# A change to a kernel

A Trainium2 kernel in raw Bass. Each change is traced through the code before it is run; then its result is given, and at the end why.

## The inputs

From the reference program:

~~~python
D_MODEL = 1024
BATCH = 1
SEQ = 256
DEPTH = 1
A_HEADS = 4
A_HEAD_DIM = 128
A_WIDTH = A_HEADS * A_HEAD_DIM
A_CHUNK = 128
B_WIDTH = 512
B_KERNEL = 31
C_HEADS = 8
C_NOPE = 64
C_ROPE = 32
C_QK_DIM = C_NOPE + C_ROPE
C_VDIM = 64
C_Q_RANK = 384
C_KV_RANK = 256
Q_BLOCK = 128
ROPE_THETA = 10000.0
N_BRANCHES = 3
N_EXPERTS = 16
EXPERT_FF = 1536
CAPACITY_FACTOR = 2
EPS = 1e-6
IN_SIZES = (
    A_WIDTH,
    A_WIDTH,
    A_WIDTH,
    A_WIDTH,
    4 * A_HEADS,
    2 * B_WIDTH,
    C_Q_RANK,
    C_KV_RANK,
    C_ROPE,
    N_BRANCHES * D_MODEL,
)
IN_WIDTH = int(sum(IN_SIZES))
IN_OFFSETS = tuple(int(o) for o in np.cumsum(IN_SIZES)[:-1])
GDN_HEADS = 4
GDN_DK = 128
GDN_DV = 128
HG_HEADS = 4
HG_DK = 128
HG_DV = 128
GDN_QK = GDN_HEADS * GDN_DK
GDN_V = GDN_HEADS * GDN_DV
HG_K = HG_HEADS * HG_DK
HG_V = HG_HEADS * HG_DV
D_MIX = GDN_V + HG_V
D_IN = 2 * GDN_QK + 2 * GDN_V + 2 * GDN_HEADS + 2 * HG_K + 2 * HG_V
CONV_K = 4
CHUNK = 64
N_EXPERTS_2 = 64
TOP_K = 8
def setup_inputs(seed=0):
    out = dict(first_inputs(seed))
    for name, value in second_inputs(seed + 1).items():
        if name != "x":
            out[name + "_2"] = value
    return out
def setup_inputs(seed=0):
    import zlib
    import numpy as np
    out = dict(_drawn_inputs(seed))
    spreads = {}
    factors = {'conv_ln_b': 8.355,
     'cq_norm_g': 6.627,
     'ckv_norm_g': 3.955,
     'q_norm_g': 7.836,
     'k_norm_g': 4.671,
     'norm1_w_2': 3.488,
     'gdn_norm_w_2': 23.901,
     'hg_lb_2': 4.297,
     'hg_norm_w_2': 21.193,
     'final_norm_w_2': 8.706,
     'a_norm_g': 7.57,
     'conv_b': 5.151,
     'conv_ln_g': 8.0,
     'ffn_norm_g': 5.501,
     'norm2_w_2': 7.29,
     'router_bias_2': 5.324}
    for name, (base, spread) in spreads.items():
        noise = np.random.default_rng([zlib.crc32(name.encode()), seed]).standard_normal(out[name].shape)
        drawn = base * np.exp(spread * noise) if base else spread * noise
        out[name] = __import__('jax').numpy.asarray(drawn.astype(out[name].dtype))
    for name, factor in factors.items():
        out[name] = (out[name] * factor).astype(out[name].dtype)
    return out
~~~

## The kernel

This version passes the check below. Parts that the changes do not touch are left out, as marked.

~~~python
from contextlib import ExitStack
import numpy as np
import concourse.bass as bass
from concourse import mybir
from concourse.alu_op_type import AluOpType as ALU
F32 = mybir.dt.float32
F32R = mybir.dt.float32r
ACT = mybir.ActivationFunctionType
AX = mybir.AxisListType
P = 128
S = 256
TT = S // P
D = 1024
KD = D // P
EPS = 1e-6
PC = 2048
SLOTS = 12
N_MIX1, MIX1_SLOTS = 57, 9
# ... lines 19 to 23 left out
def slot_of(n):
    if n < N_MIX1:
        return n % MIX1_SLOTS
# ... lines 27 to 29 left out
def landings(n):
    if n < N_MIX1:
        return n // MIX1_SLOTS + 1
    if n in ASIDE:
        return EXTRA
    return sum(1 for i in range(N_MIX1) if i % MIX1_SLOTS == slot_of(n)) + in_ring(n) // SLOTS + 1
# ... lines 36 to 49 left out
LEVELS = 7
WIDTHS = [P // 2] * 4 + [P // 4] * 8
N_EXPERT_SLOTS = 8 * len(WIDTHS)
KNOWN = [8, 32, N_EXPERT_SLOTS]
# ... lines 54 to 59 stand in the diff
    wide = [(P // 2, [2 * i, 2 * i + 1]) for i in range(16)]
    mixed = [(P // 4, [32 + 2 * i, 33 + 2 * i, 64 + 2 * i, 65 + 2 * i]) for i in range(16)]
# ... lines 62 to 70 left out
    return sum(2 * len(s) for _, s in GROUPS[:g + 2]) + sum(len(s) for _, s in GROUPS[:g + 1])
N_PIECES = 41 + 24 + 18 * E1 + 21 + 3
# ... lines 73 to 80 stand in the diff
        out[name] = (at, at + n)
        at += n
# ... lines 83 to 88 stand in the diff
        def sb(name, cols):
            return ctx.enter_context(nc.sbuf_tensor(name, [P, cols], F32))
        sems = {}
        def sem(name):
            if name not in sems:
                sems[name] = ctx.enter_context(nc.semaphore(name))
            return sems[name]
# ... lines 96 to 100 left out
        x_t = sb("x_t", TT * D).ap().rearrange("p (t d) -> p t d", t=TT)
        xn_t = sb("xn_t", TT * D).ap().rearrange("p (t d) -> p t d", t=TT)
        xnT = sb("xnT", KD * S).ap().rearrange("p (k s) -> p k s", k=KD)
        vec = sb("vec", VN).ap()
        cst = sb("cst", CN_ALL).ap()
        gmod = sb("gmod", 2 * D).ap()
# ... lines 107 to 113 left out
        def C(name, a=0, b=None):
            lo, hi = COFF[name]
            return cst[:, lo + a:(hi if b is None else lo + b)]
        ident, ones, tri = C("ident"), C("ones"), C("tri")
# ... lines 118 to 135 left out
        sq_sum = small[:, 0:2]
        rstd = small[:, 2:4]
# ... lines 138 to 152 left out
        class Steps:
            def __init__(self, eng, s):
                self.eng, self.s, self.n = eng, s, 0
            def mark(self, ins):
                ins.then_inc(self.s, 1)
                self.n += 1
                return self.n
            def settle(self, n=None):
                self.eng.wait_ge(self.s, self.n if n is None else n)
            def link(self, ins):
                self.mark(ins)
# ... lines 164 to 170 stand in the diff
        uc = cols(gmod, 0, 4, S)
# ... lines 172 to 207 left out
        part_high = [ring_r[MIX1_SLOTS + i].ap() for i in range(3)]
# ... lines 209 to 216 left out
        def branch_gate(i, j):
            return ring[MIX1_SLOTS + i].ap()[:, 512 * j:512 * (j + 1)]
# ... lines 219 to 222 left out
        ada_parts = gmod[:, D:2 * D]
        quarters = small[:, 248:249]
        ones_row = C("ones", 0, 1).to_broadcast([P, S])
# ... lines 226 to 249 left out
        xn_high, xn_low = (cols(work_r, w0 + 76 + TT * D * i, TT, D) for i in range(2))
        w0 += 76 + 2 * TT * D
# ... lines 252 to 259 left out
        z_gate = cols(flat, 0, TT, D)
        o_t = cols(turnedT, 0, TT, D)
# ... lines 262 to 294 left out
        x_high, x_low = (cols(work_r, TT * D * i, TT, D) for i in range(2))
        w0 = 2 * TT * D
# ... lines 297 to 311 left out
        y_high, y_low = work_r[:, w0:w0 + D], work_r[:, w0 + D:w0 + 2 * D]
        w0 += 2 * D
# ... lines 314 to 336 left out
        finw = gmod[:, 0:D]
# ... lines 338 to 346 left out
        def _(pe):
# ... lines 348 to 370 left out
            def turn(name, blocks, readers=1):
                ps = fill(name, readers)
                for i, (src, n) in enumerate(blocks):
                    m = src.shape[1]
                    last = pe.transpose(ps[0:m, i * n:(i + 1) * n], src, ident[0:n, 0:n])
# ... lines 376 to 408 left out
            def half_of(name, b):
# ... lines 410 to 413 left out
                                     start=(k == 0), stop=(k == KD - 1))
# ... lines 415 to 422 stand in the diff
                if meanwhile:
                    meanwhile()
                pe.wait_ge(sem("xnT_ready"), 4 * n)
# ... lines 426 to 487 left out
            def turn_modulation(n):
                for q in (2 * n, 2 * n + 1):
                    pe.wait_ge(*was_emptied(f"ada_parts{q}"))
                ps = fill(f"mod{n}")
                for c in range(8):
# ... lines 493 to 500 stand in the diff
                last = pe.matmul(ps[:, 0:S], w[:, k, 0:P], xnT[:, k, :], start=(k == 0), stop=(k == KD - 1))
# ... lines 502 to 508 left out
            for i, n in enumerate((256, 256, 160)):
                token_major(f"lat{i}", n)
                if i == 0:
                    turn_modulation(0)
                if i == 1:
                    modulate()
            for i in range(5, 9):
# ... lines 516 to 518 left out
                if i == 6:
                    turn_modulation(1)
            for i in range(4):
# ... lines 522 to 524 left out
                if i == 1:
                    turn_modulation(2)
# ... lines 527 to 532 left out
            turn_modulation(3)
# ... lines 534 to 543 left out
            for t in range(TT):
                for half in range(2):
                    ps = fill(f"ukv{t}{half}")
                    for k in range(2):
                        last = pe.matmul(ps, cT[:, 3 + k, t * P:(t + 1) * P],
# ... lines 549 to 555 stand in the diff
            complete(last, "conv_sum")
# ... lines 557 to 563 stand in the diff
            half_of("g11", 0)
            pe.wait_ge(sem("headsT_ready"), 4)
# ... lines 566 to 570 left out
            for j in range(4):
                last = pe.matmul(ps[:, 0:S], ones, usq[:, j, :], start=(j == 0), stop=(j == 3))
# ... lines 573 to 583 left out
            for i, r in enumerate((2, 4)):
                for t in range(TT):
                    last = pe.transpose(ps[:, (2 * i + t) * 64:(2 * i + t + 1) * 64],
                                        rows[r][:, t * P:(t + 1) * P], ident[0:64, 0:64])
            complete(last, "gate_cols")
            for h in range(AH):
                ps = fill(f"negA{h}")
                for d in range(2):
                    last = pe.matmul(ps[:, d * S:(d + 1) * S],
                                     ident[0:64, 32 * d + h:32 * d + h + 1].to_broadcast([64, P]),
# ... lines 594 to 606 left out
            def branch(i, src):
                for j in range(4):
# ... lines 609 to 613 left out
                            last = pe.matmul(ps[:, b * S:(b + 1) * S], w[:, k, b * P:(b + 1) * P],
                                             src[:, k, :], start=(k == 0), stop=(k == 3))
# ... lines 616 to 625 stand in the diff
            project("wo", merged_high, merged_low, [wo_high[q % 2] for q in range(4)], lambda q: f"merged{q}")
            for t in range(TT):
                pe.wait_ge(sem("x_updated"), t + 1)
                for half in range(2):
                    turn(f"xU{t}{half}", [(x_t[:, t, (4 * half + i) * P:(4 * half + i + 1) * P], P)
# ... lines 631 to 705 left out
            def turn_hidden(it, e, j):
# ... lines 707 to 709 left out
                for c in range(4):
                    last = pe.transpose(bank[7][:, 3 * CAP * c:3 * CAP * (c + 1)],
                                        hid1[j % 2][:, c * P:(c + 1) * P], ident[0:3 * CAP, 0:3 * CAP])
# ... lines 713 to 757 left out
            group1(e1_groups - 1, True)
# ... lines 759 to 765 stand in the diff
                last = pe.matmul(ps[0:64, 0:S], w[:, k, 0:64], xnT[:, k, :], start=(k == 0), stop=(k == KD - 1))
# ... lines 767 to 800 left out
            for i, r in enumerate((2, 0)):
                for t in range(TT):
                    last = pe.transpose(ps[:, (2 * i + t) * GH:(2 * i + t + 1) * GH],
                                        grow[r][:, t * P:(t + 1) * P], ident[0:GH, 0:GH])
# ... lines 805 to 815 left out
            for h in range(GH):
                ps = fill(f"bc{h}")
                for i, r in enumerate((2, 0)):
                    last = pe.matmul(ps[:, i * S:(i + 1) * S], ident[0:GH, h:h + 1].to_broadcast([GH, P]),
# ... lines 820 to 822 left out
            for i in range(4):
                ps = fill(f"l2{i}")
                for b in range(2):
                    last = pe.matmul(ps[:, b * S:(b + 1) * S], ones, qk_ss[:, 2 * i + b, :],
# ... lines 827 to 844 left out
            turn_modulation(5)
# ... lines 846 to 848 left out
            for n in range(1, LEVELS):
# ... lines 850 to 860 left out
                for half in range(2):
                    pe.wait_ge(sem("X_ready"), 2 * (n - 1) + half + 1)
                    pe.wait_ge(sem("U_ready"), 2 * n + half - 1 if n > 1 else half + 1)
                    if n < LEVELS - 1:
# ... lines 865 to 912 left out
            pe.wait_ge(sem("U_ready"), 2 * LEVELS)
# ... lines 914 to 941 left out
            for g in range(4):
                ps = fill(f"gate_rows{g}")
                for i in range(4):
                    j = 32 + 4 * g + i
                    last = pe.matmul(ps[:, i * P:(i + 1) * P], modc[:, j:j + 1].to_broadcast([P, P]), ident,
# ... lines 947 to 949 left out
            for t in range(TT):
                for n in range(2):
# ... lines 952 to 956 left out
                        release(last, "wp11")
# ... lines 958 to 964 stand in the diff
                last = pe.matmul(ps[E2 * j:E2 * (j + 1), 0:S], V("router2", k * E2, (k + 1) * E2), xnT[:, k, :],
# ... lines 966 to 979 left out
            for part in range(2):
# ... lines 981 to 989 left out
                if part == 0:
                    pe.wait_ge(sem("routed"), ROUTED["mask"])
                    for t in range(TT):
                        last = pe.matmul(T_BANK[:, 0:E2], ones, mask2[:, t, :], start=(t == 0), stop=(t == TT - 1))
                    last.then_inc(sem("tabled"), 1)
                    for t in range(TT):
                        last = pe.transpose(G_BANK[0:E2, t * P:(t + 1) * P], mask2[:, t, :], ident)
                    last.then_inc(sem("tabled"), 1)
            pe.wait_ge(sem("routed"), ROUTED["gates"])
            for t in range(TT):
                last = pe.transpose(G_BANK[0:E2, S + t * P:S + (t + 1) * P], chosen[:, t, :], ident)
            last.then_inc(sem("tabled"), 1)
            pe.wait_ge(sem("routed"), ROUTED["keys"])
            for t in range(TT):
                pe.wait_ge(sem("hidden2_ready"), t + 1)
                for f in range(2):
                    last = pe.transpose(T_BANK[:, t * DE + f * P:t * DE + (f + 1) * P],
                                        hid2[t][:, f * P:(f + 1) * P], ident)
            last.then_inc(sem("turned2"), TT)
            w = cols(next_piece(first2 + 2), 0, 2, D)
# ... lines 1010 to 1045 left out
            def turn_weighted(g):
                pe.wait_ge(sem("weighted2_ready"), g + 1)
                for t in range(TT):
                    last = pe.transpose(T_BANK[:, S + t * P:S + (t + 1) * P], weighted2[g % 2][:, t, :], ident)
# ... lines 1050 to 1064 left out
            def down2(g, half):
                width, slots = GROUPS[g]
                w = [cols(next_piece(n), 0, 2, D) for n in downs[g]]
# ... lines 1068 to 1091 left out
            for g in range(N_GROUPS + 1):
# ... lines 1093 to 1105 left out
                if g < N_GROUPS:
# ... lines 1107 to 1110 left out
                    for f in range(2):
                        last = pe.transpose(T_BANK[:, f * P:(f + 1) * P], hid2[g % 2][:, f * P:(f + 1) * P], ident)
# ... lines 1113 to 1121 left out
                if g:
                    scatter(g - 1)
# ... lines 1124 to 1130 stand in the diff
                return act.activation(out_, out_, ACT.Exp, scale=-0.5)
            def square_sums(n, updates=0):
                for t in range(TT):
                    if updates:
                        act.wait_ge(sem("x_updated"), TT * (updates - 1) + t + 1)
                    steps.mark(act.activation(xn_t[:, t, :], x_t[:, t, :], ACT.Square,
                                              accum_out=sq_sum[:, t:t + 1]))
                steps.settle()
                inverse_root(rstd, sq_sum, D).then_inc(sem("rstd_ready"), 1)
# ... lines 1140 to 1147 left out
            def read_gate(i, j):
# ... lines 1149 to 1155 stand in the diff
                if i < len(by_parts):
# ... lines 1157 to 1184 left out
            for t in range(TT):
                for i, (a, b) in enumerate(((0, CQR), (CQR, CQR + CKR))):
                    steps.mark(act.activation(junk[:, 0:b - a], c_t[:, t, a:b], ACT.Square,
                                              accum_out=ss_c[:, 2 * i + t:2 * i + t + 1]))
# ... lines 1189 to 1216 left out
            steps.mark(inverse_root(rs_c[:, 0:2], ss_c[:, 0:2], CQR))
            steps.mark(inverse_root(rs_c[:, 2:4], ss_c[:, 2:4], CKR))
# ... lines 1219 to 1253 left out
            act.activation(qk_sq, qk_t, ACT.Square).then_inc(sem("heads_squared"), 1)
            act.wait_ge(sem("head_sums"), 1)
            inverse_root(qkrs, qkss, CQK).then_inc(sem("head_rstd"), 1)
# ... lines 1257 to 1270 left out
            def probabilities(h):
                act.wait_ge(sem("score_max"), h + 1)
                for t in range(TT):
                    i = 2 * h + t
                    ins = act.activation(prob[h % 2][:, t, :], held(f"sc{h}")[:, t * S:(t + 1) * S],
                                         ACT.Exp, scale=CQK ** -0.5, bias=smax[:, i:i + 1],
                                         accum_out=ssum[:, i:i + 1])
# ... lines 1278 to 1288 left out
            act.activation(usq, uc, ACT.Square).then_inc(sem("conv_squared"), 1)
            read_gate(1, 1)
            for h in range(CH):
# ... lines 1292 to 1295 left out
                if h == 0:
                    act.wait_ge(*full("conv_var"))
                    steps.link(act.activation(usq[:, 0, :], held("conv_var")[:, 0:S], ACT.Ln, scale=1.0 / BW,
                                              bias=C("eps")))
                    steps.link(act.activation(usq[:, 0, :], usq[:, 0, :], ACT.Exp, scale=-0.5))
# ... lines 1301 to 1322 left out
            inverse_root(hrs, hss, AD).then_inc(sem("memory_rstd"), 1)
            act.preload_act_table_set("sigmoid_and_others")
            act.wait_ge(sem("conv_affine"), 1)
            act.activation(usq, uc, ACT.Sigmoid).then_inc(sem("conv_sig"), 1)
            for i in (2, 1, 0):
# ... lines 1328 to 1332 left out
                early = ring[MIX1_SLOTS + i].ap()[:, 0:(1536 if i == 2 else PC)]
# ... lines 1334 to 1356 left out
            inverse_root(rstd, sq_sum, D).then_inc(sem("rstd_ready"), 1)
            act.wait_ge(sem("rstd_ready"), 2)
            def tokens_high(t):
                act.activation(xn_high[:, t, :], x_t[:, t, :], ACT.Copy,
                               scale=rstd[:, t:t + 1]).then_inc(sem("xn_high_ready"), 1)
            act.wait_ge(sem("logits_shifted"), 1)
            for t in range(TT):
                steps.mark(act.activation(aff[:, t, :], held("router")[:, t * E1:(t + 1) * E1], ACT.Exp,
                                          scale=rstd[:, t:t + 1], bias=neg_max[:, t:t + 1],
                                          accum_out=sm1[:, t:t + 1]))
# ... lines 1367 to 1417 left out
            def modulated_rest(name):
                shift = modc[:, 0:8] if name == "xV" else modc[:, 16:24]
                act.wait_ge(sem("scales_ready"), 1 if name == "xV" else 2)
# ... lines 1421 to 1432 left out
            square_sums(3)
            for q in (8, 9):
                read_parts(q)
            modulated_rest("xV")
# ... lines 1437 to 1505 left out
            act.activation(wide(qk_ss), wide(qkv)[:, 0:8 * S], ACT.Square).then_inc(sem("qk_squared"), 1)
# ... lines 1507 to 1520 left out
            for i in range(4):
                v = wide(qk_ss)[:, 512 * i:512 * (i + 1)]
                put(f"l2{i}", v, func=ACT.Ln, bias=C("eps"))
# ... lines 1524 to 1541 left out
            for n in range(1, LEVELS):
# ... lines 1543 to 1547 left out
                if n == 1:
                    for t in range(TT):
                        steps.mark(act.activation(wide(iB)[:, 512 * t:512 * (t + 1)], o_hh[:, t, :],
                                                  ACT.Square, accum_out=oss[:, 8 + t:9 + t]))
                    steps.settle()
                    inverse_root(ors[:, 8:10], oss[:, 8:10], HH * P).then_inc(sem("o_rstd"), 1)
# ... lines 1554 to 1572 left out
            for t in range(TT):
                put(f"oA{t}", o_t[:, t, 0:512])
                for h in range(GH):
                    steps.mark(act.activation(wide(hq)[:, h * P:(h + 1) * P], o_t[:, t, h * P:(h + 1) * P],
                                              ACT.Square, accum_out=oss[:, 4 * t + h:4 * t + h + 1]))
                steps.settle()
                inverse_root(ors[:, 4 * t:4 * t + 4], oss[:, 4 * t:4 * t + 4], P).then_inc(sem("o_rstd"), 1)
# ... lines 1580 to 1583 left out
                               ACT.Copy).then_inc(emptied(f"gate_rows{g}"), 1)
            square_sums(4, updates=2)
# ... lines 1586 to 1592 stand in the diff
                           ACT.Sigmoid).then_inc(emptied("router2"), 1)
            act.wait_ge(*was_emptied("router2"))
# ... lines 1595 to 1614 left out
            def gates_of(g):
                act.activation(gate_junk, T_BANK[:, S:2 * S], ACT.Copy,
                               accum_out=place_gate[:, g:g + 1]).then_inc(sem("place_gate_ready"), 1)
# ... lines 1618 to 1647 left out
            for t in range(TT):
                act.wait_ge(sem("x_updated"), 2 * TT + t + 1)
                steps.link(act.activation(xn_t[:, t, :], x_t[:, t, :], ACT.Square,
                                          accum_out=sq_sum[:, t:t + 1]))
                inverse_root(rstd[:, t:t + 1], sq_sum[:, t:t + 1], D).then_inc(sem("rstd_ready"), 1)
        @block.vector
        def _(dve):
            steps = Steps(dve, sem("vector_steps"))
            tt, ts, stt = dve.tensor_tensor, dve.tensor_scalar, dve.scalar_tensor_tensor
            steps.mark(dve.memset(u_pad, 0.0))
            steps.mark(dve.memset(v_ext[:, :, :, AD:AD + 1], 1.0))
# ... lines 1659 to 1671 stand in the diff
                        dve.wait_ge(*full(f"{name}{t}{hk}"))
# ... lines 1673 to 1678 left out
            read_turned("xT", V("mix_g"))
            dve.wait_ge(sem("c_sig"), 1)
            tt(cact, cact, V("c"), ALU.mult).then_inc(sem("c_ready"), 1)
            by_32 = ident.rearrange("p (a b) -> p a b", b=32)[:, :, 0]
# ... lines 1683 to 1693 left out
            steps.mark(ts(rows[0], ga[0:64, 0:S], V("b_i")[0:64], None, ALU.add))
            steps.link(ts(rows[1], ga[64:128, 0:S], V("b_f")[0:64], None, ALU.add))
# ... lines 1696 to 1706 left out
            def convolve_taps(first, last):
                for k, j in ((i // 4, i % 4) for i in range(first, last)):
                    tap = V("conv_w", 31 * j + k, 31 * j + k + 1)
                    if k == 0:
                        ins = ts(uc[:, j, :], u_pad[:, j, 0:S], tap, V("conv_b", j, j + 1), ALU.mult, ALU.add)
                    else:
                        steps.settle(taps[j])
                        ins = stt(uc[:, j, :], u_pad[:, j, k:k + S], tap, uc[:, j, :], ALU.mult, ALU.add)
# ... lines 1715 to 1718 left out
                mix_rest(7 + i)
# ... lines 1720 to 1726 stand in the diff
                    steps.link(tt(cT[:, a:a + n, t * P:(t + 1) * P], cols(held(name), 0, n, P),
# ... lines 1728 to 1746 left out
            steps.link(ts(rows[3], rows[3], -1.0, None, ALU.mult))
# ... lines 1748 to 1757 left out
                    steps.mark(tt(v, v, repeated(V(g), CH), ALU.mult))
# ... lines 1759 to 1764 stand in the diff
                    steps.mark(tt(o, a, b, ALU.mult))
                steps.settle()
# ... lines 1767 to 1773 stand in the diff
                               ALU.mult, ALU.add))
# ... lines 1775 to 1777 left out
            def conv_affine():
                dve.wait_ge(sem("conv_rstd"), 1)
                steps.link(tt(uc, uc, usq[:, 0:1, :].to_broadcast([P, 4, S]), ALU.mult))
                for j in range(4):
                    steps.mark(ts(uc[:, j, :], uc[:, j, :], V("ln_g", j, j + 1), V("ln_b", j, j + 1),
# ... lines 1783 to 1785 left out
            def score_max(h):
# ... lines 1787 to 1789 left out
                ts(smax[:, 2 * h:2 * h + 2], smax[:, 2 * h:2 * h + 2], -CQK ** -0.5, None,
# ... lines 1791 to 1812 left out
            def combine(h):
                for d in range(2):
# ... lines 1815 to 1822 left out
                    for t in range(TT):
                        if d == 0:
                            ins = ts(h_t[:, t, h, :], m[:, t, 0:AD], den[:, t:t + 1], None, ALU.mult)
# ... lines 1826 to 1831 left out
            for h in range(AH + 1):
                if h < AH:
# ... lines 1834 to 1836 left out
                    for d, kt, q, a, b in areas:
                        steps.mark(ts(warg[h % 2][:, a:b], held(f"negA{h}")[:, d * S + q:d * S + q + b - a],
# ... lines 1839 to 1844 left out
                    steps.link(tt(warg[h % 2], warg[h % 2], C("mmask"), ALU.mult))
# ... lines 1846 to 1865 left out
            for i in range(2):
# ... lines 1867 to 1875 stand in the diff
                              spread(V("a_g"), P), ALU.mult))
# ... lines 1877 to 1890 left out
            steps.mark(dve.tensor_reduce(by_expert, ident.rearrange("p (j e) -> p e j", e=32)[:, 0:E1, :], AX.X,
# ... lines 1892 to 1911 left out
            for t in range(TT):
                for n in range(2):
                    dve.wait_ge(*full(f"wo{t}{n}"))
                    v = x_t[:, t, n * 512:(n + 1) * 512]
# ... lines 1916 to 1918 left out
            for t, half in ((0, 1), (1, 0)):
                dve.wait_ge(*full(f"xU{t}{half}"))
                steps.link(dve.tensor_copy(xnT[:, 4 * half:4 * half + 4, t * P:(t + 1) * P],
# ... lines 1922 to 1928 stand in the diff
            lg = held("router")[:, 0:TT * E1].rearrange("p (t e) -> p t e", t=TT)
            steps.link(dve.tensor_reduce(mx1, lg, AX.X, ALU.max))
            dve.wait_ge(sem("rstd_ready"), 2)
            steps.link(stt(neg_max, mx1, -1.0, rstd, ALU.mult, ALU.mult))
            dve.nop().then_inc(sem("logits_shifted"), 1)
            def tokens_low(t):
                dve.wait_ge(sem("xn_high_ready"), t + 1)
                stt(xn_low[:, t, :], x_t[:, t, :], rstd[:, t:t + 1], xn_high[:, t, :], ALU.mult,
# ... lines 1937 to 1947 left out
            steps.link(ts(affw, affw, 0.0, None, ALU.is_lt))
# ... lines 1949 to 1953 left out
            def onehot_of1(first, last):
                for t in range(TT):
                    oh = onehot[:, t, first * CAP:last * CAP].rearrange("p (e c) -> p e c", c=CAP)
                    steps.mark(tt(oh, repeated(C("iota"), last - first), spread(slot_t[:, t, first:last], CAP),
# ... lines 1958 to 1963 left out
            for k in range(KD):
                dve.wait_ge(*full(f"xg_first{k}"))
                steps.link(ts(xg_first[:, k, :], held(f"xg_first{k}")[:, 0:P], V("ffn_g", k, k + 1), None, ALU.mult))
# ... lines 1967 to 1985 left out
            def add_back(it):
                for i in range(4):
                    t, half = divmod(i, 2)
                    dve.wait_ge(sem("scattered"), it * 4 + (i + 2))
                    v = x_t[:, t, half * 512:(half + 1) * 512]
                    tt(v, v, bank[6 + i % 2], ALU.add).then_inc(sem("scatter_read"), 1)
            hidden_of(0, 0)
            for k in range(0, KD, 2):
                dve.wait_ge(*full(f"xg{k}"))
                steps.link(ts(xg_rest[:, k, :], held(f"xg{k}")[:, 0:3 * P], V("ffn_g", k, k + 1), None, ALU.mult))
# ... lines 1996 to 2009 left out
            def read_modulated(name, weight, shift, scale):
# ... lines 2011 to 2019 left out
                dve.wait_ge(sem("xnT_ready"), 12 if name == "xV" else 16)
# ... lines 2021 to 2027 left out
            read_modulated("xV", V("n1w"), modc[:, 0:8], modc[:, 8:16])
# ... lines 2029 to 2034 left out
            ts(oml, lb, -1.0, 1.0, ALU.mult, ALU.add).then_inc(sem("oml_ready"), 1)
# ... lines 2036 to 2040 left out
            for h in range(HH):
                v = hk[:, 2 * h:2 * h + 2, :]
                steps.mark(ts(v, v, oml[:, h:h + 1], None, ALU.mult))
# ... lines 2044 to 2055 left out
            steps.link(ts(grow[1], grow[1], nexpa, -1.0, ALU.mult, ALU.mult))
# ... lines 2057 to 2079 left out
            def add_level(n):
                for i in range(2):
                    dve.wait_ge(*full(f"hl{n}{i}"))
                    at = AT[:, 4 * i:4 * i + 4, :]
                    mask = ident if n == 0 else C("levels", (n - 2) * P, (n - 1) * P)
# ... lines 2085 to 2089 left out
            def convolve(pair):
                dve.wait_ge(*was_emptied(f"S{pair + 5}"))
                marks = [0] * 2
                for k in range(CONV2):
                    for i, j in enumerate((2 * pair, 2 * pair + 1)):
                        tap = V("conv2_w", CONV2 * j + k, CONV2 * j + k + 1)
                        if k == 0:
                            ins = ts(qkv[:, j, :], pad2[:, j, 0:S], tap, None, ALU.mult)
# ... lines 2098 to 2165 left out
            for i in range(2):
                h4 = slice(4 * i, 4 * i + 4)
                steps.settle()
                tt(Ui[:, h4, :], repeated(ident, 4), Lm[:, h4, :], ALU.subtract).then_inc(sem("U_ready"), 1)
# ... lines 2170 to 2285 left out
            ts(wide(mask2), wide(chosen), -2e30, None, ALU.is_lt).then_inc(sem("routed"), 1)
# ... lines 2287 to 2290 left out
            for t in range(TT):
                steps.mark(ts(chosen[:, t, :], chosen[:, t, :], wsum[:, t:t + 1], ROUTE_SCALE, ALU.mult,
# ... lines 2293 to 2308 left out
            def fetch(stage):
                a, b = ([0] + KNOWN)[stage], KNOWN[stage]
                steps.link(ts(taken[:, 0:b - a], slot_key[:, a:b], float(E2), float(E2), ALU.is_lt, ALU.mult))
                dve.wait_ge(sem("owners_found"), b // 8)
                tt(fetched[:, a:b], taken[:, 0:b - a], owner[:, a:b], ALU.add).then_inc(sem("owners_known"), 1)
            for i, width in enumerate(WIDTHS):
# ... lines 2315 to 2317 left out
                steps.link(ts(taken, keys, top[:, 7:8], float(E2 * width), ALU.is_ge, ALU.mult))
# ... lines 2319 to 2326 left out
            steps.mark(ts(slot_is, slot_owner, C("row"), None, ALU.is_equal))
            steps.link(tt(slot_left, slot_key, slot_owner, ALU.add))
            dve.nop().then_inc(sem("routed"), 1)
            steps.link(ts(slot_left, slot_left, 1.0 / E2, 1.0 - FAR - (E2 - 1.0) / E2, ALU.mult, ALU.add))
# ... lines 2331 to 2365 left out
            def evacuate(b, q, in_):
                dve.wait_ge(sem("gathered"), 4 * b + q + 1)
                for i in range(2):
                    k = 2 * q + i
                    ins = ts(xg2[b % 2][:, k, :], in_[:, i * S:(i + 1) * S], scol1[:, k:k + 1],
                             modc[:, 16 + k:17 + k], ALU.mult, ALU.add)
                ins.then_inc(sem("xg2_by_dve"), 1)
            def oneT_of(g):
# ... lines 2374 to 2378 left out
                ts(oneT[g % 3], cols(T_BANK, S, TT, P), 0.0, None, ALU.is_gt).then_inc(sem("oneT_ready"), 1)
# ... lines 2380 to 2412 left out
            for t in range(TT):
                for n in range(2):
                    v, y = x_t[:, t, n * 512:(n + 1) * 512], ytmp[n]
                    steps.link(tt(y, y_acc[t][n], gmod[:, D + n * 512:D + (n + 1) * 512], ALU.mult))
# ... lines 2417 to 2419 left out
            for t in range(TT):
                dve.wait_ge(sem("rstd_ready"), 4 + t + 1)
                stt(xn_t[:, t, :], x_t[:, t, :], rstd[:, t:t + 1], finw, ALU.mult,
                    ALU.mult).then_inc(sem("out_ready"), 1)
        @block.gpsimd
        def _(pool):
# ... lines 2426 to 2454 left out
            for n in range(1, LEVELS):
                for i in range(2):
# ... lines 2457 to 2461 left out
                    nc.gpsimd.tensor_tensor(Lm[:, h4, :], LT[:, h4, :],
                                            repeated(C("levels", n * P, (n + 1) * P), 4),
                                            ALU.mult).then_inc(sem("Lm_ready"), 1)
            pool.wait_ge(sem("x_high_ready"), 1)
# ... lines 2466 to 2477 stand in the diff
            landing = [n for n in range(N_MIX1, n_pieces) if n not in ASIDE]
            for m, n in enumerate(landing[:SLOTS]):
                if m < 5:
                    sp.wait_ge(piece_used, N_MIX1 - 9 + m + 1)
                elif m < 8:
                    sp.wait_ge(sem("merged_ready"), 4)
                else:
                    sp.wait_ge(piece_used, N_MIX1 - 4 + (m - 8) + 1)
                sp.dma_start(ring[slot_of(n)].ap(), stream_in[n]).then_inc(landed[slot_of(n)], 16)
            for i, n in enumerate(ASIDE):
                if i == EXTRA - 2:
                    sp.wait_ge(sem("rstd_ready"), 2)
                if i == EXTRA - 1:
                    sp.wait_ge(*full("logit_parts"))
                sp.dma_start(ring[slot_of(n)].ap(), stream_in[n]).then_inc(landed[slot_of(n)], 16)
            for m, n in enumerate(landing[SLOTS:3 * SLOTS]):
                sp.wait_ge(piece_used, landing[m] + 1)
                sp.dma_start(ring[slot_of(n)].ap(), stream_in[n]).then_inc(landed[slot_of(n)], 16)
            full_rounds = len(landing) // SLOTS
            with sp.Fori(3, full_rounds) as i:
                for m in range(SLOTS):
                    sp.wait_ge(piece_used, i * SLOTS + (N_MIX1 + EXTRA + m + 1 - SLOTS))
                    sp.dma_start(ring[LATER[m]].ap(), stream_in[i * SLOTS + (N_MIX1 + EXTRA + m)]
                                 ).then_inc(landed[LATER[m]], 16)
            for n in range(N_MIX1 + EXTRA + full_rounds * SLOTS, n_pieces):
                sp.wait_ge(piece_used, n + 1 - SLOTS)
                sp.dma_start(ring[slot_of(n)].ap(), stream_in[n]).then_inc(landed[slot_of(n)], 16)
            def expert_piece(n, s, part):
                e = sp.value_load(fetched[0:1, s:s + 1], min_val=0, max_val=2 * E2 - 1)
                sp.wait_ge(piece_used, n + 1 - SLOTS)
                sp.dma_start(ring[slot_of(n)].ap(), experts_in[(e % E2) * 3 + part],
                             cond=e < E2).then_inc(landed[slot_of(n)], 16)
            sp.wait_ge(piece_used, order.index("wp1") + 1)
            stages = 0
            n = n_pieces
            for g in range(N_GROUPS + 1):
                if g < N_GROUPS:
# ... lines 2515 to 2517 left out
                    sp.wait_ge(sem("owners_known"), stages)
# ... lines 2519 to 2526 left out
            for t in range(TT):
                sp.wait_ge(sem("out_ready"), t + 1)
                sp.dma_start(out[0, t * P:(t + 1) * P], xn_t[:, t, :]).then_inc(sem("stored"), 16)
            sp.wait_ge(sem("stored"), 16 * TT)
def k_major(w):
    return w.reshape(w.shape[0] // P, P, w.shape[1]).transpose(1, 0, 2)
def layout(a):
# ... lines 2534 to 2536 left out
    for name, n in (("q", 512), ("k", 512), ("v", 512), ("o", 512), ("g", 16), ("glu", 1024),
                    ("cq", CQR), ("ckv", CKR), ("kr", CR), ("gts", 3 * D)):
# ... lines 2539 to 2545 left out
    gate = np.zeros((D, S), f)
# ... lines 2547 to 2563 left out
    for i in range(3):
        w = (a["w_a_out"], a["w_b_out"], a["w_c_out"])[i][0]
        ys = []
        for j in range(4):
            put_k(f"g{j}{i}", z["gts"][:, D * i + S * j:D * i + S * (j + 1)])
# ... lines 2569 to 2575 left out
    for i, kind in enumerate((0, 1, 3, 4, 2, 5)):
        for q in range(4):
            put_k(f"ada{4 * i + q}", ada[:, D * kind + S * q:D * kind + S * (q + 1)])
# ... lines 2579 to 2583 left out
    ab = np.zeros((D, S), f)
# ... lines 2585 to 2615 left out
    vals = dict(
# ... lines 2617 to 2624 left out
        b_ada=np.concatenate([column(a["b_ada_2"][0][D * i:D * (i + 1)]) for i in (0, 1, 3, 4, 2, 5)], 1),
# ... lines 2626 to 2635 left out
def constants():
# ... lines 2637 to 2639 left out
    tri = (s <= t).astype(f)
    one = np.ones((P, P), f)
    mask = np.concatenate([tri, one, tri, tri.T, one, tri.T], 1) * f(AD ** -0.5)
    levels = [((s < t) & ((s ^ t) >= 2 ** n) & ((s ^ t) < 2 ** (n + 1))).astype(f) for n in range(LEVELS)]
# ... lines 2644 to 2647 left out
    vals = dict(ident=np.eye(P, dtype=f), ones=one, tri=tri, mmask=mask, levels=np.concatenate(levels, 1),
                iota=np.tile(np.arange(1, CAP + 1, dtype=f), (P, 1)),
                gbefore=np.tile((g[None, :] < g[:, None]).astype(f).reshape(1, -1), (P, 1)),
                cos=by_tile(np.cos(ang)), sin=by_tile(np.sin(ang)), eps=np.full((P, 1), EPS, f),
                row=i.astype(f).reshape(P, 1))
    return np.concatenate([vals[n].astype(f).reshape(P, w) for n, w in CST.items()], 1)
# ... lines 2654 to 2680 left out
~~~

## The check

Each version is built for the chip and then run in the instruction-level simulator with its race detector on. The run must end, and the outputs must be finite and agree with the reference within bounds. A version can fail by a data race, a semaphore race, a deadlock, NaN or inf, wrong values, a read of memory that it has not written, or a refusal by the build. The simulator fills memory that was never written with NaN and refuses most reads of bytes that still belong to an earlier tile.

## Change 1, to the kernel above

~~~diff
--- before.py
+++ after.py
@@ -54,6 +54,7 @@
 FAR = 512.0
 WP_ORDER = (2, 3, 0, 1)
 GATES_BY_ACT = dict(decay_rate=1, lb=2, keep=3, query=4, log_keep=5, decay_log=6)
+BRANCHES = dict(conv_done=1, heads_roped=2, memory_normed=3, conv_out=4)
 ROUTED = dict(mask=1, gates=2, keys=3, slots=4)
 TABLED = dict(counts=1, mask=2, gates=3, places=4, slot_gates=5)
 def slot_groups():
@@ -73,8 +74,8 @@
 VEC = dict(mix_g=8, conv_w=124, conv_b=4, ln_g=4, ln_b=4, a_g=4, cq_g=3, ckv_g=2, qn_g=96, kn_g=96,
            b_i=1, b_f=1, ffn_g=8, router=128, c=8, b_ada=48, n1w=8, conv2_w=48, a_log=1, dt=1, og=8,
            lb0=4, lb1=4, n2w=8, router2=512, rbias=64)
-CST = dict(ident=128, ones=128, tri=128, mmask=768, levels=LEVELS * 128, iota=32, gbefore=64,
-           cos=32, sin=32, eps=1, row=1)
+CST = dict(ident=128, ones=128, eps=1, row=1, tri=128, mmask=768, levels=LEVELS * 128, iota=32, gbefore=64,
+           cos=32, sin=32)
 def offsets(widths):
     at, out = 0, {}
     for name, n in widths.items():
@@ -83,6 +84,7 @@
     return out, at
 VOFF, VN = offsets(VEC)
 COFF, CN_ALL = offsets(CST)
+CN_FIRST = COFF["tri"][0]
 def build(nc, x_in, stream_in, experts_in, vec_in, cst_in, finw_in, out, order, e1_groups=E1 // 4):
     ctx = ExitStack()
     with ctx:
@@ -164,7 +166,7 @@
                 self.settle()
         landed = [sem(f"landed{i}") for i in range(SLOTS)] + [sem("landed_extra")] * EXTRA
         piece_used = sem("piece_used")
-        inputs_landed = sem("inputs_landed")
+        x_landed, inputs_landed, constants_landed = sem("x_landed"), sem("inputs_landed"), sem("constants_landed")
         flat = xn_t.rearrange("p t d -> p (t d)")
         c_t = cols(flat, 0, TT, CQR + CKR + CR)
         usq = cols(flat, 0, 4, S)
@@ -415,8 +417,8 @@
                 if b:
                     release(last, name)
             def turn_x(name, n, meanwhile=None):
-                pe.wait_ge(sem("x_normed"), n)
                 for t in range(TT):
+                    pe.wait_ge(sem("x_normed"), TT * n + t + 1)
                     for hk in range(2):
                         turn(f"{name}{t}{hk}", [(xn_t[:, t, (4 * hk + i) * P:(4 * hk + i + 1) * P], P)
                                                 for i in range(4)])
@@ -493,8 +495,8 @@
                     last = pe.matmul(ps[:, c:c + 1], ada_parts[:, c * P:(c + 1) * P], quarters,
                                      start=True, stop=True)
                 complete(last, f"mod{n}")
-            pe.wait_ge(inputs_landed, 48)
-            turn_x("xT", 1)
+            pe.wait_ge(inputs_landed, 32)
+            turn_x("xT", 0)
             w = cols(piece("F0"), 0, KD, S)
             ps = fill("gates_a")
             for k in range(KD):
@@ -549,7 +551,7 @@
                                          w[:, k, half * 512:(half + 1) * 512],
                                          start=(k == 0), stop=(k == 1))
                     (release if t and half else complete)(last, f"ukv{t}{half}")
-            pe.wait_ge(sem("conv_done"), 1)
+            pe.wait_ge(sem("branches"), BRANCHES["conv_done"])
             ps = fill("conv_sum")
             for j in range(4):
                 last = pe.matmul(ps[:, 0:S], ones, uc[:, j, :], start=(j == 0), stop=(j == 3))
@@ -557,7 +559,7 @@
             feature_major("g01")
             feature_major("g02")
             feature_major("g10")
-            pe.wait_ge(sem("heads_roped"), 1)
+            pe.wait_ge(sem("branches"), BRANCHES["heads_roped"])
             for g in (0, 2, 1, 3):
                 for t in range(TT):
                     turn(f"hT{g}{t}", [(qk_t[:, t, 4 * g + i, :], P) for i in range(4)])
@@ -616,10 +618,10 @@
                     (release if j % 2 else complete)(last, f"y{j}{i}_")
             pe.wait_ge(sem("oT_ready"), 4)
             branch(2, oT)
-            pe.wait_ge(sem("memory_normed"), 1)
+            pe.wait_ge(sem("branches"), BRANCHES["memory_normed"])
             for t in range(TT):
                 turn(f"memT{t}", [(h_t[:, t, h, :], P) for h in range(AH)])
-            pe.wait_ge(sem("conv_out"), 1)
+            pe.wait_ge(sem("branches"), BRANCHES["conv_out"])
             branch(1, uc)
             pe.wait_ge(sem("memT_ready"), 2)
             branch(0, hT)
@@ -759,7 +761,7 @@
             pe.wait_ge(sem("scatter_read"), 4 * e1_groups + 1)
             modulate()
             modulate()
-            turn_x("xV", 3, lambda: turn_modulation(4))
+            turn_x("xV", 1, lambda: turn_modulation(4))
             w = cols(piece("S0"), 0, KD, S)
             ps = fill("rows2")
             for k in range(KD):
@@ -958,7 +960,7 @@
                     else:
                         complete(last, f"wp{t}{n}")
             rotation[:] = list(range(8))
-            turn_x("xW", 4)
+            turn_x("xW", 2)
             ps = fill("logit2_parts")
             for k in range(KD):
                 j = k % 2
@@ -1124,7 +1126,6 @@
         @block.scalar
         def _(act):
             steps = Steps(act, sem("scalar_steps"))
-            act.wait_ge(inputs_landed, 48)
             def inverse_root(out_, in_, n):
                 steps.link(act.activation(out_, in_, ACT.Ln, scale=1.0 / n,
                                           bias=C("eps")[0:in_.shape[0]]))
@@ -1149,7 +1150,12 @@
                 act.wait_ge(*full(f"g{j}{i}"))
                 act.activation(branch_gate(i, j), held(f"g{j}{i}"), ACT.Copy).then_inc(emptied(f"g{j}{i}"), 1)
             act.preload_act_table_set("natural_log_exp_and_others")
-            square_sums(1)
+            act.wait_ge(x_landed, 16)
+            for t in range(TT):
+                steps.mark(act.activation(xn_t[:, t, :], x_t[:, t, :], ACT.Square, accum_out=sq_sum[:, t:t + 1]))
+            steps.settle()
+            act.wait_ge(inputs_landed, 32)
+            inverse_root(rstd, sq_sum, D).then_inc(sem("rstd_ready"), 1)
             act.preload_act_table_set("sigmoid_and_others")
             act.activation(cact, V("c"), ACT.Sigmoid).then_inc(sem("c_sig"), 1)
             def mix_high(i):
@@ -1586,7 +1592,7 @@
             act.dma_start(finw, finw_in).then_inc(sem("final_w_landed"), 16)
             modulated_rest("xW")
             act.preload_act_table_set("sigmoid_and_others")
-            act.wait_ge(sem("x_normed"), 4)
+            act.wait_ge(sem("x_normed"), 3 * TT)
             act.activation(x_high, xn_t, ACT.Copy).then_inc(sem("x_high_ready"), 1)
             act.wait_ge(*full("router2"))
             act.activation(wide(score), held("router2")[:, 0:TT * E2],
@@ -1659,13 +1665,12 @@
             for r in (1, 2, 3, 4, 5):
                 steps.mark(dve.memset(rows[r], 0.0))
             steps.settle()
-            dve.wait_ge(inputs_landed, 48)
+            dve.wait_ge(x_landed, 16)
+            dve.wait_ge(inputs_landed, 32)
             def scale_x(n):
                 dve.wait_ge(sem("rstd_ready"), n)
                 for t in range(TT):
-                    steps.mark(ts(xn_t[:, t, :], x_t[:, t, :], rstd[:, t:t + 1], None, ALU.mult))
-                steps.settle()
-                dve.nop().then_inc(sem("x_normed"), 1)
+                    ts(xn_t[:, t, :], x_t[:, t, :], rstd[:, t:t + 1], None, ALU.mult).then_inc(sem("x_normed"), 1)
             def read_turned(name, gain):
                 for t in range(TT):
                     for hk in range(2):
@@ -1720,7 +1725,7 @@
             assert 7 + len(until) == len(by_parts)
             convolve_taps(until[-1], 4 * BK)
             steps.settle()
-            dve.nop().then_inc(sem("conv_done"), 1)
+            dve.nop().then_inc(sem("branches"), 1)
             for t in range(TT):
                 for name, a, n, gain in ((f"cqT{t}", 0, 3, V("cq_g")), (f"ckvT{t}", 3, 2, V("ckv_g"))):
                     dve.wait_ge(*full(name))
@@ -1759,6 +1764,8 @@
             steps.settle()
             for t in range(TT):
                 r1, r2 = qk_t[:, t, :, CN:CN + 16], qk_t[:, t, :, CN + 16:CQK]
+                if t == 0:
+                    dve.wait_ge(constants_landed, 16)
                 cos, sin = (repeated(C(n, 16 * t, 16 * t + 16), 2 * CH) for n in ("cos", "sin"))
                 parts = [cols(qk_sq.rearrange("p t h d -> p (t h d)"), 256 * i, 2 * CH, 16) for i in range(4)]
                 for o, (a, b) in zip(parts, ((r1, cos), (r2, sin), (r2, cos), (r1, sin))):
@@ -1767,7 +1774,7 @@
                 steps.mark(tt(r1, parts[0], parts[1], ALU.subtract))
                 steps.mark(tt(r2, parts[2], parts[3], ALU.add))
                 steps.settle()
-            dve.nop().then_inc(sem("heads_roped"), 1)
+            dve.nop().then_inc(sem("branches"), 1)
             dve.wait_ge(*full("conv_sum"))
             for j in range(4):
                 steps.mark(stt(uc[:, j, :], held("conv_sum")[:, 0:S], -1.0 / BW, uc[:, j, :],
@@ -1867,9 +1874,9 @@
                 dve.wait_ge(*was_emptied(f"vo{i + 2}"))
             steps.link(tt(h_t.rearrange("p t h d -> p (t h d)"), h_t.rearrange("p t h d -> p (t h d)"),
                           so_t.rearrange("p t d -> p (t d)"), ALU.mult))
-            dve.nop().then_inc(sem("memory_normed"), 1)
+            dve.nop().then_inc(sem("branches"), 1)
             dve.wait_ge(sem("conv_sig"), 1)
-            tt(uc, uc, usq, ALU.mult).then_inc(sem("conv_out"), 1)
+            tt(uc, uc, usq, ALU.mult).then_inc(sem("branches"), 1)
             for t in range(TT):
                 dve.wait_ge(*full(f"memT{t}"))
                 steps.link(tt(hT[:, :, t * P:(t + 1) * P], cols(held(f"memT{t}"), 0, 4, P),
@@ -1922,7 +1929,6 @@
                                            cols(held(f"xU{t}{half}"), 0, 4, P)))
                 dve.nop().then_inc(emptied(f"xU{t}{half}"), 1)
                 dve.nop().then_inc(sem("xnT_ready"), 1)
-            dve.nop().then_inc(sem("x_normed"), 1)
             dve.wait_ge(*full("logit_parts"))
             dve.tensor_copy(logit_parts, held("logit_parts")[:, 0:S]).then_inc(emptied("logit_parts"), 1)
             dve.wait_ge(*full("router"))
@@ -2466,12 +2472,14 @@
             nc.gpsimd.tensor_tensor(x_low, xn_t, x_high, ALU.subtract).then_inc(sem("x_low_ready"), 1)
         @block.sync
         def _(sp):
-            sp.dma_start(x_t, x_in.rearrange("o (t p) d -> p (o t) d", p=P)).then_inc(inputs_landed, 16)
-            sp.dma_start(cst, cst_in).then_inc(inputs_landed, 16)
+            sp.dma_start(x_t, x_in.rearrange("o (t p) d -> p (o t) d", p=P)).then_inc(x_landed, 16)
+            sp.dma_start(cst[:, 0:CN_FIRST], cst_in[:, 0:CN_FIRST]).then_inc(inputs_landed, 16)
             sp.dma_start(vec, vec_in).then_inc(inputs_landed, 16)
             n_pieces = len(order)
             assert order.index("e0gu0") == N_MIX1
             for n in range(N_MIX1):
+                if n == MIX1_SLOTS:
+                    sp.dma_start(cst[:, CN_FIRST:], cst_in[:, CN_FIRST:]).then_inc(constants_landed, 16)
                 if n >= MIX1_SLOTS:
                     sp.wait_ge(piece_used, n + 1 - MIX1_SLOTS)
                 sp.dma_start(ring[slot_of(n)].ap(), stream_in[n]).then_inc(landed[slot_of(n)], 16)
~~~

### Trace

1. The hunks in order.
   - `BRANCHES` numbers four events.
   - `CST` moves `eps` and `row` ahead of `tri`, and `CN_FIRST` is the column where `tri` starts.
   - Three landing semaphores replace one.
   - `turn_x` waits per token tile on `x_normed`.
   - PE waits for `inputs_landed` 32 and calls `turn_x` with n = 0, 1, 2.
   - Four PE waits move to `branches`.
   - ACT loses its opening wait and writes the first `square_sums` inline.
   - ACT's `x_normed` wait becomes `3 * TT`.
   - `scale_x` increments on the `ts` itself, with no mark and no settle.
   - DVE's four increments move to `branches`, and a `constants_landed` wait stands before the rope.
   - The `x_normed` nop after the xU loop goes.
   - SP splits the constants DMA in two.

2. Layout of `cst`. The widths ident 128, ones 128, eps 1, row 1 sum to 258, so `CN_FIRST` = 258. The host packs with `for n, w in CST.items()` and reads come from `COFF`, so both sides follow the new order. The total is unchanged. `tri` starts at byte 1032, a multiple of 4, which meets the Trainium skill's operand start alignment in its SBUF page. The two DMAs cover 0:258 and 258:end, disjoint and complete.

3. Landing counts. `x_landed` gets one 16. `inputs_landed` gets 16 from the first constants and 16 from `vec`. Could 32 be met with one of them partial? The skill's DMA page says that only the full count proves that data landed. The total ever posted is 32, so reaching it needs every part of both. A leftover 48 would hang; the printed waits on PE, ACT and DVE all say 32.

4. ACT at the start. Before its first wait stand only function definitions and `preload_act_table_set`, as printed. Then `act.wait_ge(x_landed, 16)` precedes the two Squares reading `x_t`. `steps.settle()` waits for both `accum_out` results. `inverse_root` reads `C("eps")` at column 256, inside 0:258, after `act.wait_ge(inputs_landed, 32)`. `V("c")` comes later still. No early read of NaN bytes is left here.

5. DVE and PE at the start. DVE waits for `x_landed` and `inputs_landed`, then `scale_x(1)` waits for `rstd_ready` 1. PE waits for 32 and reads `ident` (columns 0:128). PE does not wait for `x_landed`, but it reads `xn_t`, which needs `x_normed`; its direct reads of `x_t` come in xU after `x_updated`. The Squares' junk in `xn_t` was settled before `rstd_ready`, so DVE's overwrite is ordered.

6. `x_normed` counts. Each `scale_x` adds 2, and the passing code had it at 1, 3 and 4, with the xU nop as 2.
   - First call: 1, 2. `turn_x("xT", 0)` waits for 2*0+0+1 = 1, then 2.
   - Second call: 3, 4. `turn_x("xV", 1)` waits for 3, then 4.
   - Third call: 5, 6. `turn_x("xW", 2)` waits for 5, then 6. ACT waits for 3*2 = 6 before reading all of `xn_t`.

   The removed nop was value 2, and no printed wait uses it. Lines hidden between could hold such a wait, but none is printed.

7. Does the missing settle matter in `scale_x`? The increment now rides on the `ts`, an engine instruction, so it fires at completion; the PSUM page asks exactly for that. VectorE's queue is strict FIFO by the same page, so value 1 belongs to t = 0. PE may read tile 0 while DVE writes tile 1: columns 0:1024 and 1024:2048 are disjoint. Later rewrites of `x_t`, `xn_t` and `rstd` come behind PE results that followed both waits, for example DVE's `wait_ge(*full(f"wo{t}{n}"))`. Later settles count only marked instructions, and `self.n` is not raised by the unmarked ones, so no settle waits for a missing increment.

8. Could a settle of earlier DVE marks have been needed by what follows `scale_x`? At the first call, `steps.settle()` already stands after the memsets. At the later calls, `read_modulated` reads PE's transposes only after waiting for them. The neighbouring lines there are partly left out, and the printed ones show no dependency on that settle.

9. `branches`. DVE program order is: nop after `convolve_taps` and settle (1), nop after the rope loop's settle (2), nop after a `steps.link` (3), and `tt(uc, uc, usq)` (4). A nop is a sequencer instruction and is no completion signal, so is each one guarded? Yes: `link` and `settle` wait for the engine work first. Could increment 4 overtake 3? The nop is executed before the `tt` is issued, so it cannot. PE waits for 1, 2, 3, 4 in that same order, so no wait demands a later event than before. All increments come from one engine, so no wait can be met by a stranger.

10. The late constants. Their DMA is issued at n = 9, ahead of the first `piece_used` wait, so nothing PE does can block it. Readers in the tail:
   - `cos` and `sin` are first read by DVE after `dve.wait_ge(constants_landed, 16)`, at t = 0.
   - `mmask` is read by DVE afterwards in program order.
   - `levels`, `iota` and `gbefore` belong to the experts and the second mixer, and the printed pool read of `C("levels", ...)` is far downstream of DVE.
   - `tri` has no printed reader other than its name.

   Is there a PE or ACT reader of `tri` before DVE's wait? PE's printed work before `BRANCHES["heads_roped"]` uses `ident`, `ones` and weights: `gates_a`, latents, modulation, `ukv`, `conv_sum`. After value 2, the data's landing is ordered for PE as well. The gate columns and `negA` come after `headsT_ready`. The hidden lines may hold a reader of `tri`, so a small doubt stays.

11. `C("eps")` in ACT's conv variance and in `l2` lies in the early part. `C("row")` at column 257 is also early, and DVE waited for it.

12. Weighing. No certain fault was found: counts agree at every printed trip, and each new increment follows completed work. The riskiest new access is the tail of `cst`, closed for `cos` and `sin` by `dve.wait_ge(constants_landed, 16)` and for PE by the `branches` value 2 behind it. The forecast is a pass, with the remaining risk in an unprinted early reader of `tri` or an unprinted wait on an old name.

Verdict before the run: it passes the check (chance of passing: 86 in 100).

### Result

The version failed with a data race.

~~~text
RaceCondition: Single-core race (core 0)
READ(xnT) without proper synchronization with prior op WRITE(xnT) which is DVE instruction #10, but this READ is only synchronized with DVE instructions through #9.
Prior Instruction I-8868 : DVE TensorTensor wait:S[bank_full0]>=1 out=[dt.float32@xnT_set:[[2048, 128], [256, 4], [1, 128]]] in=[dt.float32@bank0_set:[[512, 128], [1, 512]], dt.float32@vec_set:[[1197, 128], [1, 4], [0, 128]]] op=AluOpType.mult  update:S[vector_steps]++1
Current Instruction I-73 :  PE Matmult wait:S[landed0]>=16 out=[dt.float32@bank4_set:[[512, 128], [1, 256]]] in=[dt.float32@xnT_set:[[2048, 128], [1, 256]], dt.float32@piece0_set:[[2048, 128], [1, 128]]] start_tensor_calc=True stop_tensor_calc=False tile_size=(128, 128) tile_position=(0, 0) 
~~~

## Trying a fix

The PE read of `xnT` with `landed0` is the first matmul of `gates_a`. DVE has seven memsets, then two `ts` of `scale_x(1)`: #8 and #9. #10 is the first multiply by `mix_g` in `read_turned`. PE's last `x_normed` wait covers #9. `turn_x` ends with `pe.wait_ge(sem("xnT_ready"), 4 * n)`; the change renumbered n from 1, 3, 4 to 0, 1, 2 for `x_normed`, so this wait became 0. At `xV` and `xW` it became 4 and 8. The xU loop still adds four to `xnT_ready` but nothing to `x_normed`, so the needed values are 4, 12, 16; `read_modulated` itself waits for 12 and 16. The repair must count xU's round again. The shared wait mends all three calls and keeps the new `x_normed` numbering.

~~~diff
--- before.py
+++ after.py
@@ -425,5 +425,5 @@
                 if meanwhile:
                     meanwhile()
-                pe.wait_ge(sem("xnT_ready"), 4 * n)
+                pe.wait_ge(sem("xnT_ready"), 4 * (n + 1 + (n > 0)))
             def project(name, high, low, w_high, factor):
                 outs = [(t, n, fill(f"{name}{t}{n}")) for t in range(TT) for n in range(2)]
~~~

The expression gives 4, 12 and 16 for n = 0, 1, 2, exactly the values of the passing kernel, so PE again waits for every write of `xnT` before it reads. No increment changes, so no new deadlock is expected. What remains is a fault the first one hid: a left-out early reader of `tri`, or a left-out wait on `x_normed` with its old numbering. Neither shows in print, so a pass is likely. Chance of passing: 88 in 100.

The patched version passed the check.

The run confirms that the shared wait closes the reported race and that none of the later faults feared in the forecast shows in the simulator; the patched version was not run on a chip. The patch cures the fault and gives up nothing of the change. One count needs correcting: "The xU loop still adds four to `xnT_ready`". The printed loop, `for t, half in ((0, 1), (1, 0))`, adds two; the other two likely come from left-out lines.

## Why change 1 failed

The rule comes from the message and the Trainium skill's overview page: engines run in parallel and are ordered only by semaphores, so unsynced access to the same memory is a real hazard. A wait for `xnT_ready` >= 0 is always met and orders nothing. A chip could be harmed, since the matmul could read `xnT` before DVE fills it. Before the change, waits of 4, 12 and 16 protected these lines.

The trace in hindsight. Step 6 fell short: its counts of `x_normed` hold, but it followed `turn_x("xT", 0)`, `turn_x("xV", 1)` and `turn_x("xW", 2)` only through `TT * n + t + 1`, as if `n` had no other use. The printed context of the same function holds `pe.wait_ge(sem("xnT_ready"), 4 * n)`, and no step visited it.

DVE's unchanged `dve.wait_ge(sem("xnT_ready"), 12 if name == "xV" else 16)` was a printed cross-check on the totals. Removing the xU nop lowered the count of `x_normed`, but the nop on `xnT_ready` beside it stayed, so one number could no longer serve both semaphores.

Step 12's "counts agree at every printed trip" is therefore false, and its choice of the `cst` tail as the riskiest access missed `xnT`. The nine DVE instructions ahead of the first `xnT` write could also have been counted before the run. Steps 3 and 9, on the landing counts and on `branches`, are consistent with the printed code, and the patched version passed with both unchanged.

To carry over. When a change renumbers an argument passed to a helper, substitute the new values into every use of that argument in the helper, above all waits on other semaphores whose increments did not change.
